# A change to a kernel

A Trainium2 kernel in Tile. Each change is traced through the code before it is run; then its result is given, and at the end why.

## The inputs

From the reference program:

~~~python
D_MODEL = 1024
BATCH = 1
SEQ = 1024
DEPTH = 2
CHUNK = 64
Q_BLOCK = 128
N_EVEN = (DEPTH + 1) // 2
N_ODD = DEPTH // 2
MLA_HEADS = 8
MLA_Q_LORA = 384
MLA_KV_LORA = 256
MLA_NOPE = 64
MLA_ROPE = 32
MLA_V = 64
SB_HEADS = 8
SB_HEAD_DIM = 64
SB_W = SB_HEADS * SB_HEAD_DIM
AB_WIDTH = MLA_HEADS * MLA_V + SB_W
AB_IN = MLA_Q_LORA + MLA_KV_LORA + MLA_ROPE + 3 * SB_W + AB_WIDTH
DIFF_HEADS = 8
DIFF_HEAD_DIM = 64
DIFF_QK = DIFF_HEADS * 2 * DIFF_HEAD_DIM
DIFF_WIDTH = DIFF_HEADS * 2 * DIFF_HEAD_DIM
DIFF_IN = 2 * DIFF_QK + 2 * DIFF_WIDTH
REL_BUCKETS = 32
REL_MAX_DIST = 128
ROPE_THETA = 10000.0
NORM_EPS = 1e-6
SUBLN_EPS = 1e-5
NEG_INF = -1e30
kernel_name = 'hybrid_mla_stickbreak_diffattn_encoder'
_drawn_inputs = setup_inputs
def setup_inputs(seed: int = 0) -> dict:
    key = jax.random.key(seed)
    ks = jax.random.split(key, 24)
    nrm = lambda k, shape, s: jax.random.normal(k, shape, jnp.float32) * s
    D = D_MODEL
    return {
        'x': nrm(ks[0], (BATCH, SEQ, D), 1.0),
        'c': nrm(ks[1], (BATCH, D), 1.0),
        'pos_offset': (jax.random.randint(ks[2], (BATCH,), 0, 64) * CHUNK).astype(jnp.int32),
        'rel_bias_table': nrm(ks[3], (REL_BUCKETS, DIFF_HEADS), 0.5),
        'ada_w': nrm(ks[4], (DEPTH, D, 3 * D), D ** -0.5),
        'ada_b': nrm(ks[5], (DEPTH, 3 * D), 0.01),
        'norm_g': 1.0 + nrm(ks[6], (DEPTH, D), 0.01),
        'final_g': 1.0 + nrm(ks[7], (D,), 0.01),
        'ab_w_in': nrm(ks[8], (N_EVEN, D, AB_IN), D ** -0.5),
        'ab_q_norm_g': 1.0 + nrm(ks[9], (N_EVEN, MLA_Q_LORA), 0.01),
        'ab_kv_norm_g': 1.0 + nrm(ks[10], (N_EVEN, MLA_KV_LORA), 0.01),
        'ab_w_uq': nrm(ks[11], (N_EVEN, MLA_Q_LORA, MLA_HEADS * (MLA_NOPE + MLA_ROPE)), MLA_Q_LORA ** -0.5),
        'ab_w_ukv': nrm(ks[12], (N_EVEN, MLA_KV_LORA, MLA_HEADS * (MLA_NOPE + MLA_V)), MLA_KV_LORA ** -0.5),
        'ab_w_out': nrm(ks[13], (N_EVEN, AB_WIDTH, D), AB_WIDTH ** -0.5),
        'dif_w_in': nrm(ks[14], (N_ODD, D, DIFF_IN), D ** -0.5),
        'dif_lam_q1': nrm(ks[15], (N_ODD, DIFF_HEAD_DIM), 0.1),
        'dif_lam_k1': nrm(ks[16], (N_ODD, DIFF_HEAD_DIM), 0.1),
        'dif_lam_q2': nrm(ks[17], (N_ODD, DIFF_HEAD_DIM), 0.1),
        'dif_lam_k2': nrm(ks[18], (N_ODD, DIFF_HEAD_DIM), 0.1),
        'dif_subln_g': 1.0 + nrm(ks[19], (N_ODD, 2 * DIFF_HEAD_DIM), 0.01),
        'dif_w_out': nrm(ks[20], (N_ODD, DIFF_WIDTH, D), DIFF_WIDTH ** -0.5),
    }
def setup_inputs(seed=0):
    import zlib
    import numpy as np
    out = dict(_drawn_inputs(seed))
    spreads = {}
    factors = {'ada_b': 4.59,
     'norm_g': 8.0,
     'final_g': 34.347,
     'ab_q_norm_g': 8.0,
     'ab_kv_norm_g': 8.0,
     'dif_lam_q1': 4.693,
     'dif_lam_k1': 6.304,
     'dif_lam_q2': 4.985,
     'dif_lam_k2': 8.0,
     'dif_subln_g': 64.0,
     'rel_bias_table': 3.043}
    for name, (base, spread) in spreads.items():
        noise = np.random.default_rng([zlib.crc32(name.encode()), seed]).standard_normal(out[name].shape)
        drawn = base * np.exp(spread * noise) if base else spread * noise
        out[name] = __import__('jax').numpy.asarray(drawn.astype(out[name].dtype))
    for name, factor in factors.items():
        out[name] = (out[name] * factor).astype(out[name].dtype)
    return out
~~~

## The kernel

This version passes the check below. Parts that the changes do not touch are left out, as marked.

~~~python
import math
from contextlib import ExitStack
import numpy as np
import concourse.bass as bass
import concourse.tile as tile
from concourse import mybir
from concourse.masks import make_identity
from concourse._compat import with_exitstack
F32 = mybir.dt.float32
F32R = mybir.dt.float32r
BF16 = mybir.dt.bfloat16
I32 = mybir.dt.int32
AF = mybir.ActivationFunctionType
ALU = mybir.AluOpType
AX = mybir.AxisListType
PSUM = bass.MemoryType.PSUM
DRAM = bass.MemoryType.DRAM
P = 128
D = 1024
S = 1024
KC = D // P
NT = S // P
NB_AB = 22
NEG = -1e30
ORDER = (4, 0, 5, 1, 6, 2, 7, 3)
ORDER_SEQ = (0, 1, 4, 2, 3, 5, 6, 7)
LAM_INIT = 0.8 - 0.6 * math.exp(-0.3)
NREL = 1152
NZB = 4
VB0 = 2
EH = "pool"
EL = "pool"
N_FILL = (3, 3, 2, 3, 2, 3, 4, 4)
QB1 = 3
N_AHEAD = ((0, "vs", 1), (1, "zt", 2), (2, "w_st", 2), (3, "w_st", 2))
SC = "aava"
WLO = ("vec", "vec", "vec", "pool", "pool")
PT1 = 3
MFT = (2, 3)
ZB1 = 2
INV_FREQ = (
# ... lines 42 to 46 left out
BUCKET_STARTS = (
# ... lines 48 to 52 left out
def _two_pi_parts():
    rest = 2.0 * math.pi
    parts = []
    for _ in range(3):
        m, e = math.frexp(rest)
        part = math.ldexp(math.floor(m * 1024.0) / 1024.0, e)
        parts.append(part)
        rest -= part
    parts.append(rest)
    return parts
@with_exitstack
def kernel_body(ctx, tc, a, out):
    nc = tc.nc
    mm = nc.tensor.matmul
    def dma(dst, src):
        dst = dst.bitcast(F32) if dst.dtype == F32R else dst
        src = src.bitcast(F32) if src.dtype == F32R else src
        return nc.sync.dma_start(dst, src)
    const = ctx.enter_context(tc.tile_pool(name="const", bufs=1))
    wpool = ctx.enter_context(tc.tile_pool(name="wpool", bufs=2))
    rpool = ctx.enter_context(tc.tile_pool(name="rpool", bufs=16))
    dram = ctx.enter_context(tc.tile_pool(name="dram", bufs=1, space=DRAM))
    ps_s = ctx.enter_context(tc.tile_pool(name="ps_s", bufs=3, space=PSUM))
    ps_t = ctx.enter_context(tc.tile_pool(name="ps_t", bufs=2, space=PSUM))
    ps_v = ctx.enter_context(tc.tile_pool(name="ps_v", bufs=1, space=PSUM))
    ps_d = ctx.enter_context(tc.tile_pool(name="ps_d", bufs=2, space=PSUM))
    def res(name, dt=F32R):
        return rpool.tile([P, S], dt, name=name, tag="res")
    def s_bank():
        return ps_s.tile([P, 512], F32, name="sc", tag="sc")
    def t_bank():
        return ps_t.tile([P, 512], F32, name="tr", tag="tr")
    def v_bank():
        return ps_v.tile([P, 512], F32, name="pv", tag="pv")
    def d_bank():
        return ps_d.tile([P, 512], F32, name="psd", tag="psd")
    zs_d = dram.tile([4, P, S], F32, name="zs_d")
    yh_d = [dram.tile([8, P, S], F32, name=f"yh{i}_d") for i in range(2)]
    yl_d = [dram.tile([8, P, S], F32, name=f"yl{i}_d") for i in range(2)]
    cqh_d = dram.tile([3, P, S], F32, name="cqh_d")
    cql_d = dram.tile([3, P, S], F32, name="cql_d")
    ckh_d = dram.tile([2, P, S], F32, name="ckh_d")
    ckl_d = dram.tile([2, P, S], F32, name="ckl_d")
    tq_d = dram.tile([2, P, S], F32, name="tq_d")
    rq_d = dram.tile([NT, P], F32, name="rq_d")
    rkv_d = dram.tile([NT, P], F32, name="rkv_d")
    krot_d = dram.tile([P, S], F32, name="krot_d")
    xp_d = dram.tile([S, D], F32, name="xp_d")
    x1_d = dram.tile([S, D], F32, name="x1_d")
    rel_r = dram.tile([8, NREL], F32, name="rel_r")
    rel_d = dram.tile([8, 24, NREL], F32, name="rel_d")
    rin_d = dram.tile([8, NT, P], F32, name="rin_d")
    rst_d = dram.tile([8, NT, P], F32, name="rst_d")
    gate_d = dram.tile([2, D], F32, name="gate_d")
    smalls = const.tile([P, 82], F32, name="smalls")
# ... lines 108 to 110 left out
    identf = const.tile([P, P], F32, name="identf")
    make_identity(nc, identf)
    identb = const.tile([P, P], BF16, name="identb")
    make_identity(nc, identb)
    ones_sq = const.tile([P, P], F32, name="ones_sq")
    nc.gpsimd.memset(ones_sq, 1.0)
    ones = ones_sq[:, 0:1]
    mask_sb = const.tile([P, P], BF16, name="mask_sb")
# ... lines 119 to 121 left out
    mask_ch = const.tile([P, P], BF16, name="mask_ch")
    nc.gpsimd.memset(mask_ch, 0.0)
    nc.gpsimd.memset(mask_ch[0:64, 64:128], NEG)
    modc = [const.tile([P, 16], F32, name=f"modc{i}") for i in range(2)]
    gsc = [const.tile([P, 8], F32, name=f"gsc{i}") for i in range(2)]
    c_act = const.tile([P, 8], F32, name="c_act")
    neglam = const.tile([P, 1], F32, name="neglam")
    subgl = const.tile([P, 1], F32, name="subgl")
    def sub(eng, out_, x_, y_):
        return (nc.vector if eng == "vec" else nc.gpsimd).tensor_tensor(out_, x_, y_, op=ALU.subtract)
    def split(hi, lo, src, eng_hi="act", eng_lo="vec"):
        if eng_hi == "act":
            nc.scalar.copy(hi, src)
        else:
            (nc.vector if eng_hi == "vec" else nc.gpsimd).tensor_copy(hi, src)
        return sub(eng_lo, lo, src, hi.bitcast(F32))
    def wprep(src, n=1024, eng_hi="act", eng_lo="pool", alloc=None):
        st = wpool.tile([P, 1024], F32, name="w_st", tag="w_st")
        dma(st[:, :n], src)
        alloc = alloc or (lambda name: wpool.tile([P, 1024], F32R, name=name, tag=name))
        hi, lo = alloc("w_hi"), alloc("w_lo")
        split(hi[:, :n], lo[:, :n], st[:, :n], eng_hi, eng_lo)
        return hi[:, :n], lo[:, :n]
    def mm3(ps, sh, sl, mh, ml, start, stop):
        mm(ps, sh, mh, start=start, stop=False)
        mm(ps, sh, ml, start=False, stop=False)
        mm(ps, sl, mh, start=False, stop=stop)
    def dense_fm(w, rhs, evac, bank=None):
        wh, wl = (t.rearrange("p (k c) -> p k c", c=P) for t in w)
        nk = len(rhs)
        for half in range(2):
            ps = (bank or d_bank)()
            sl = slice(half * 512, half * 512 + 512)
            for k in range(nk):
                mm3(ps, wh[:, k, :], wl[:, k, :], rhs[k][0][:, sl], rhs[k][1][:, sl], k == 0, k == nk - 1)
            evac(ps, half, sl)
    def rstd_cols(pool, ss, n, scale, eps, name, extra=None, bufs=2):
        h, r, t = (pool.tile([P, n], F32, name=name + x, tag=name + x, bufs=bufs) for x in "hrt")
        if extra is None:
            nc.vector.tensor_scalar(h, ss, scale, eps, op0=ALU.mult, op1=ALU.add)
        else:
            nc.vector.scalar_tensor_tensor(t, extra, eps, extra, op0=ALU.mult, op1=ALU.mult)
            nc.vector.scalar_tensor_tensor(h, ss, scale, t, op0=ALU.mult, op1=ALU.add)
        ri = r.bitcast(I32)
        nc.vector.tensor_scalar(ri, h.bitcast(I32), 1, None, op0=ALU.logical_shift_right)
        nc.vector.tensor_scalar(ri, ri, -1, 0x5F3759DF, op0=ALU.mult, op1=ALU.add)
        nc.vector.tensor_scalar(h, h, -0.5, None, op0=ALU.mult)
        for _ in range(3):
            nc.vector.tensor_mul(t, r, r)
            nc.vector.tensor_mul(t, t, h)
            nc.vector.scalar_tensor_tensor(r, t, 1.5, r, op0=ALU.add, op1=ALU.mult)
        return r
    def row_out(pool, cols, n, dst, bank):
        tr = bank()
        nc.tensor.transpose(tr[0:n, 0:P], cols, identf)
        row = pool.tile([16, P], F32, name="row", tag="row", bufs=2)
        nc.vector.tensor_copy(row[0:n], tr[0:n, 0:P])
        dma(dst, row[0:n])
    def row_bc(src, n):
        o = src.rearrange("(o t) p -> o (t p)", o=1)
        if src.shape[0] == NT:
            return o.to_broadcast([n, S])
        return o.rearrange("o (b x) -> o b x", b=2).to_broadcast([n, 2, 256])
    def cols_bc(dg, cols, bank):
        ps = bank()
        for n in range(4):
            sl = slice(n * P, n * P + P)
            nc.vector.tensor_scalar(dg[:, sl], identf, cols[:, n:n + 1], None, op0=ALU.mult)
            mm(ps[:, sl], ones_sq, dg[:, sl], start=True, stop=True)
        return ps
    def row_sums(tile_of, nt, bank):
        ps = bank()
        for t in range(nt):
            mm(ps[:, t:t + 1], tile_of(t), ones, start=True, stop=True)
        return ps[:, 0:nt]
    def modulate(pool, hT, layer, k, sl, src, eng_hi, eng_lo, tag="hf", bufs=3):
        hf = pool.tile([P, 512], F32, name="hf", tag=tag, bufs=bufs)
        nc.scalar.activation(hf, src, AF.Identity, scale=gsc[layer][:, k:k + 1], bias=modc[layer][:, k:k + 1])
        return split(hT[k][0][:, sl], hT[k][1][:, sl], hf, eng_hi, eng_lo)
    def mod_finish(layer):
        nc.vector.tensor_scalar(gsc[layer], modc[layer][:, 8:16], 1.0, None, op0=ALU.add)
        nc.vector.tensor_mul(gsc[layer], gsc[layer], ng[:, layer * 8:layer * 8 + 8])
    def z_evac(z, func, scale):
        def evac(ps, half, sl):
            nc.scalar.activation(z[:, sl], ps, func, scale=scale)
            if func == AF.Sigmoid:
                nc.vector.tensor_mul(z[:, sl], z[:, sl], ps)
            else:
                nc.vector.scalar_tensor_tensor(z[:, sl], z[:, sl], 1.0, ps, op0=ALU.add, op1=ALU.mult)
        return evac
    def v_evac(vs, scale=None):
        def evac(ps, half, sl):
            if scale is None:
                nc.scalar.copy(vs[:, sl], ps)
            else:
                nc.vector.tensor_mul(vs[:, sl], ps, scale[:, sl])
        return evac
    def v_rows(vs, hi, lo, n):
        for g in range(2):
            tr = t_bank()
            for j in range(4):
                nc.tensor.transpose(tr[:, j * P:(j + 1) * P], vs[:, (4 * g + j) * P:(4 * g + j + 1) * P], identf)
            src = tr.rearrange("p (t e d) -> p t e d", t=4, e=n)
            nc.scalar.copy(hi(g), src)
            sub("vec", lo(g), src, hi(g).bitcast(F32))
    def v_pair(vs, vt):
        v_rows(vs, lambda g: vt[:, 4 * g:4 * g + 4, 0::3, :], lambda g: vt[:, 4 * g:4 * g + 4, 1:3, :], 2)
    def pieces(i):
        L = P * (i + 1)
        if i < 4:
            return [(0, L, max(256, L))]
        return [(0, 512, 512), (512, L - 512, max(256, L - 512))]
    def scores(i, pairs, mask):
        q = slice(i * P, i * P + P)
        got = []
        for lo_, n, nn in pieces(i):
            ps = s_bank()
            diag = mask is not None and lo_ <= i * P < lo_ + n
            for m, (st, mv) in enumerate(pairs):
                mm(ps[:, :nn], st[:, q], mv[:, lo_:lo_ + nn], start=m == 0, stop=not diag and m == len(pairs) - 1)
            if diag:
                mm(ps[:, i * P - lo_:i * P - lo_ + P], identb, mask, start=False, stop=True)
            got.append((ps[:, :n], slice(lo_, lo_ + n)))
        return got
    def transpose_chunk(c, pa, pb):
        tiles = []
        for j in range(c + 1):
            tr = t_bank()
            lo_ = 0 if j < c else P
            if j < c:
# ... lines 252 to 255 left out
            th = pools["pt"].tile([P, 512], F32R, name="pt_h", tag="pt_h")
            tl = pools["pt"].tile([P, 512], F32R, name="pt_l", tag="pt_l")
# ... lines 258 to 263 left out
    def pv_chunk(dst, tiles, passes):
        n = len(tiles)
        for j, tt in enumerate(tiles):
            for m in range(2):
                kb = 2 * j + 1 - m
                ps_ = passes(kb)
                for x, (st, w) in enumerate(ps_):
                    mm(dst, st, tt[w][:, m * 256:m * 256 + 256],
                       start=j == 0 and m == 0 and x == 0,
                       stop=j == n - 1 and m == 1 and x == len(ps_) - 1)
    def run_heads(weights_fn, passes, done, mid=None, seq=False):
        pt = {}
        pv = None
        order, mids, turns = (ORDER_SEQ, (4, 7), (2, 5, 6, 7)) if seq else (ORDER, (3, 7), (2, 3, 6, 7))
        for idx, i in enumerate(order):
# ... lines 279 to 281 left out
            if idx in turns:
# ... lines 283 to 285 left out
                if n % 2 == 0:
                    pv = v_bank()
                tiles = transpose_chunk(c, pt[2 * c], pt[2 * c + 1])
                pv_chunk(pv[:, b * 256:b * 256 + 256], tiles, passes)
                if n % 2 == 1:
                    done(pv, n // 2)
    def w_tile(i):
        if i < 4:
            return pools["pw"].tile([P, 512], F32, name="f0", tag="f0", bufs=2)
        return pools["pw"].tile([P, 1024], F32, name="g0", tag="g0", bufs=3)
    def u_tile(i):
        if i < 4:
            return pools["pu"].tile([P, 514], F32, name="f1", tag="f1", bufs=2)
        return pools["pu"].tile([P, 1026], F32, name="g1", tag="g1", bufs=2)
    def qk_dense(w, hT, b_t, bank=None):
        a_t = pools["qk"].tile([P, S], F32R, name="qk_a", tag="qk_a")
        k_t = pools["qk"].tile([P, S], F32R, name="qk_k", tag="qk_k")
        def evac(ps, half, sl):
            split(a_t[:, sl], k_t[:, sl], ps, "act", "vec")
        dense_fm(w, hT, evac, bank)
        dma(b_t[0:64], k_t[0:64])
        dma(k_t[0:64], a_t[64:128])
        dma(a_t[64:128], a_t[0:64])
        return a_t, b_t, k_t
    def zero_lo(n, pool):
        ts = [pool.tile([P, S], F32R, name=f"qk_b{j}", tag=f"qk_b{j}", bufs=1) for j in range(n)]
        for t_ in ts:
            nc.gpsimd.memset(t_[64:128].bitcast(F32), 0.0)
        return ts
    def half_passes(vt, e):
        st = lambda kb: vt[:, kb, 2 * e:2 * e + 2, :].rearrange("p s d -> p (s d)")
        return lambda kb: [(st(kb), 0), (st(kb), 1)]
    def par_view(ap, par, seq=False):
        if seq:
            return halves(ap[:, 512 * par:512 * par + 512])
        return ap.rearrange("p (b c x) -> p c b x", b=2, c=2)[:, par]
    def halves(ap):
        return ap.rearrange("p (b x) -> p b x", b=2)
    def col(i, seq=False):
        return i if seq else (i // 2) % 2 * 4 + i // 4 * 2 + i % 2
    def put_y(layer, blk, par, y, keep, pool, tag_h, tag_l, bufs):
        if keep is not None:
            split(halves(keep[par][0]), halves(keep[par][1]), y, "act", "vec")
            return
        yh = pool.tile([P, 512], F32R, name="yh", tag=tag_h, bufs=bufs)
        yl = pool.tile([P, 512], F32R, name="yl", tag=tag_l, bufs=bufs)
        split(halves(yh), halves(yl), y, "act", "pool")
        dma(par_view(yh_d[layer][blk], par), halves(yh))
        dma(par_view(yl_d[layer][blk], par), halves(yl))
    def keep_y():
        return [(pools["qk"].tile([P, S], F32R, name="y_h", tag="qk_a")[:, :512],
                 pools["qk"].tile([P, S], F32R, name="y_l", tag="qk_k")[:, :512]) for _ in range(2)]
    def finish_half(pool, pv, par, e, ot, seq=False):
        mine = slice(0, 64) if e == 0 else slice(64, 128)
        other = slice(64, 128) if e == 0 else slice(0, 64)
        cp = pool.tile([P, 512], F32, name="cp", tag="cp", bufs=1)
        nc.scalar.copy(cp[mine], pv[other])
        nc.vector.tensor_tensor(par_view(ot, par, seq)[mine], halves(pv)[mine], halves(cp)[mine], op=ALU.add)
    def load_wo(layer, half, f2s, alloc, gate, eng):
        wo = {}
        for f2 in f2s:
            st = wpool.tile([P, 1024], F32, name="w_st", tag="w_st")
# ... lines 348 to 357 left out
    def load_y(layer, t, f0, n, pool=None):
        yt = []
        for src, nm in ((yh_d[layer], "hi"), (yl_d[layer], "lo")):
            if pool is None:
                y_ = wpool.tile([P, 1024], F32R, name="w_" + nm, tag="w_" + nm)
            else:
                y_ = pool.tile([P, 4 * P], F32R, name="y_" + nm, tag="y_" + nm, bufs=2)
            y_ = y_.rearrange("p (f c) -> p f c", c=P)[:, :n, :]
            dma(y_, src[f0:f0 + n, :, t * P:t * P + P].rearrange("f p c -> p f c"))
            yt.append(y_)
        return {f0 + j: (yt[0][:, j, :], yt[1][:, j, :]) for j in range(n)}
    def rows_of(y2, t, f, seq=False):
        o = col(t, seq) % 4 * P
        return {f: tuple(y_[:, o:o + P] for y_ in y2[col(t, seq) // 4])}
    def cycle_bank():
        cyc[0] += 1
        return (s_bank, s_bank, s_bank, d_bank, d_bank)[cyc[0] % 5]()
    def out_half(ys, wo, fs, x_, xr, bank):
        ps = bank()
        for n, f in enumerate(fs):
            mm3(ps, ys[f][0], ys[f][1], wo[f][0], wo[f][1], n == 0, n == len(fs) - 1)
        nc.vector.tensor_tensor(x_, ps, xr, op=ALU.add)
    def load_gate(pool, layer, half, tag="gate", bufs=1):
        g = pool.tile([P, 512], F32, name="gate", tag=tag, bufs=bufs)
        dma(g, gate_d[layer:layer + 1, half * 512:half * 512 + 512].to_broadcast([P, 512]))
        return g
    pools = {}
    cyc = [0]
    FIN_BANK = (t_bank, s_bank)
    NLD = 6
    hT = [(res(f"h0h{k}"), res(f"h0l{k}")) for k in range(KC)]
    with tc.tile_pool(name="a0", bufs=1, reuse_waits="tile") as a0:
        sgc = a0.tile([P, 8], F32, name="sgc")
        nc.scalar.activation(sgc, c_sb, AF.Sigmoid)
        nc.vector.tensor_mul(c_act, c_sb, sgc)
        cb = a0.tile([P, D], F32, name="cb", tag="cs")
        dma(cb, a["c"].to_broadcast([P, D]))
        csg = a0.tile([P, D], F32, name="csg", tag="junkd")
        nc.scalar.activation(csg, cb, AF.Sigmoid)
        nc.vector.tensor_mul(cb, cb, csg)
        ada_st = {}
        def ada_load(k):
            ada_st[k] = a0.tile([P, 2, D], F32, name="ada_st", tag="ld", bufs=NLD)
            return dma(ada_st[k].rearrange("p i d -> p (i d)"), a["ada_t"][k - 1] if k else a["ada_0"])
        def wide(name, tag):
            return a0.tile([P, S], F32, name=name, tag=tag, bufs=4)
        def x_load(g):
            ts = []
            for t in range(4 * g, 4 * g + 4):
                xt = wide("xt", "ab"[g])
                dma(xt, a["x"][t * P:t * P + P, :])
                ts.append(xt)
            return ts
        def x_norm(xts):
            ss = a0.tile([P, 4], F32, name="ss", tag="ss", bufs=2)
            for j, xt in enumerate(xts):
                junk = a0.tile([P, D], F32, name="junk", tag="junk")
                nc.scalar.activation(junk, xt, AF.Square, accum_out=ss[:, j:j + 1])
            rs = rstd_cols(a0, ss, 4, 1.0 / D, 1e-6, "rc")
            for j, xt in enumerate(xts):
                if SC[j] == "a":
                    nc.scalar.activation(xt, xt, AF.Copy, scale=rs[:, j:j + 1])
                else:
                    last = nc.vector.tensor_scalar(xt, xt, rs[:, j:j + 1], None, op0=ALU.mult)
            return last
        def dots(st):
            m = a0.tile([P, 2], F32, name="adm", tag="adm", bufs=4)
            for n in range(2):
                junk = a0.tile([P, D], F32, name="junkd", tag="junkd")
                nc.vector.tensor_tensor_reduce(junk, st[:, n, :], cb, op0=ALU.mult, op1=ALU.add, scale=1.0, scalar=0.0,
                                               accum_out=m[:, n:n + 1])
            return m
        def ada_block(k):
            m = dots(ada_st[k]) if k else a0_ps
            nc.vector.tensor_tensor(modc[0][:, k::8], m, adab[:, k:16:8], op=ALU.add)
            return nc.vector.scalar_tensor_tensor(gsc[0][:, k:k + 1], modc[0][:, 8 + k:9 + k], 1.0, ng[:, k:k + 1],
                                                  op0=ALU.add, op1=ALU.mult)
        def x_mod(g, k, xts, lo):
            tr = t_bank()
            for j in range(4):
                nc.tensor.transpose(tr[:, j * P:(j + 1) * P], xts[j][:, k * P:(k + 1) * P], identf)
            hf = a0.tile([P, 512], F32, name="hf", tag="hf", bufs=3)
            sl = slice(g * 512, g * 512 + 512)
            nc.scalar.activation(hf, tr, AF.Identity, scale=gsc[0][:, k:k + 1], bias=modc[0][:, k:k + 1])
            hi = nc.scalar.copy(hT[k][0][:, sl], hf)
            return sub(lo, hT[k][1][:, sl], hf, hT[k][0][:, sl].bitcast(F32)), hi
        in_a0 = lambda tag, bufs: (lambda t_: (lambda name: t_[:, 0 if name == "w_hi" else 1, :]))(
            a0.tile([P, 2, 1024], F32R, name="wl", tag=tag, bufs=bufs))
        wl = []
        def w_load(b):
            alloc = (lambda name: wpool.tile([P, 1024], F32R, name=name, tag=name)) if b < 2 else \
                in_a0("acc", 1) if b == 2 else in_a0("ld", NLD)
            hi, lo = alloc("w_hi"), alloc("w_lo")
            st = wpool.tile([P, 1024], F32, name="w_st", tag="w_st") if b < 2 else wide("wst", "b")
            dma(st, a["w0"][16 + b])
            split(hi, lo, st, "act", WLO[b])
            wl.append(tuple(t_.rearrange("p (k c) -> p k c", c=P) for t_ in (hi, lo)))
        x0 = x_load(0)
        ada_load(0)
        a0_ps = v_bank()[:, 0:2]
        st0 = ada_st[0].rearrange("p i d -> p (i d)").rearrange("p (k i c) -> p k i c", i=2, c=P)
        for n in range(2):
            for k in range(KC):
                mm(a0_ps[:, n:n + 1], st0[:, k, n, :], c_act[:, k:k + 1], start=k == 0, stop=k == KC - 1)
        normed = x_norm(x0)
        with tc.issue_after(normed.ins):
            known = ada_block(0)
            x_mod(0, 0, x0, "vec")
            with tc.issue_after(known.ins):
                for b in (0, 1):
                    w_load(b)
# ... lines 469 to 473 left out
        loaded = ada_load(3)
        with tc.issue_after(loaded.ins):
            x1 = x_load(1)
        fb = [s_bank(), s_bank(), s_bank(), d_bank(), d_bank()]
        for k in range(KC):
            if k + 1 < KC:
                known = ada_block(k + 1)
                _, done = x_mod(0, k + 1, x0, "vec")
                if k + 4 < KC:
                    held = ada_load(k + 4)
            if k == 2:
                with tc.issue_after(known.ins), tc.issue_after(done.ins):
                    x_norm(x1)
            for b in range(5):
                mm3(fb[b], wl[b][0][:, k, :], wl[b][1][:, k, :], hT[k][0][:, :512], hT[k][1][:, :512], k == 0, k == KC - 1)
        sqt = {}
        def latent_evac(b, half, ps):
            sl = slice(half * 512, half * 512 + 512)
            if b % 2 == 0:
                sqt[half, b // 2] = wide("lsq", "ab"[half])
            gain, hi_d, lo_d, j = (qg, cqh_d, cql_d, b) if b < 3 else (kvg, ckh_d, ckl_d, b - 3)
            nc.scalar.activation(sqt[half, b // 2][:, b % 2 * 512:b % 2 * 512 + 512], ps, AF.Square)
            lh = a0.tile([P, 512], F32R, name="lat_h", tag="lat_h", bufs=2)
            ll = a0.tile([P, 512], F32R, name="lat_l", tag="lat_l", bufs=2)
            nc.scalar.activation(lh, ps, AF.Copy, scale=gain[:, j:j + 1])
            nc.vector.scalar_tensor_tensor(ll, ps, gain[:, j:j + 1], lh.bitcast(F32), op0=ALU.mult, op1=ALU.subtract)
            dma(hi_d[j][:, sl], lh)
            return dma(lo_d[j][:, sl], ll)
        for k in range(KC):
            ready, _ = x_mod(1, k, x1, "vec")
        for b in range(5):
            latent_evac(b, 0, fb[b])
        for b in range(5):
            ps = (s_bank, d_bank)[b % 2]()
            for k in range(KC):
                mm3(ps, wl[b][0][:, k, :], wl[b][1][:, k, :], hT[k][0][:, 512:], hT[k][1][:, 512:], k == 0, k == KC - 1)
            latent_evac(b, 1, ps)
        with tc.issue_after(ready.ins):
            pos_i = a0.tile([P, 1], I32, name="pos_i")
            dma(pos_i, a["pos"].to_broadcast([P, 1]))
            pos_f = a0.tile([P, 1], F32, name="pos_f")
            nc.vector.tensor_copy(pos_f, pos_i)
            ar = a0.tile([P, S], F32, name="ar", tag="ld", bufs=NLD)
            dma(ar, a["arange"].to_broadcast([P, S]))
            cs = a0.tile([P, S], F32, name="cs", tag="cs")
            nred = a0.tile([P, S], F32, name="nred", tag="junkd")
# ... lines 520 to 526 left out
            nc.vector.tensor_scalar(ar, ar, -3.1415925, None, op0=ALU.max)
            nc.scalar.activation(cs, ar, AF.Sin, scale=cst[:, 3:4])
            lamt = a0.tile([P, 4, 64], F32, name="lamt", tag="ld", bufs=NLD)
            dma(lamt.rearrange("p n d -> p (n d)"), a["lam"].to_broadcast([P, 256]))
            lj = a0.tile([P, 2, 64], F32, name="lj")
            nc.vector.tensor_mul(lj, lamt[:, 0::2, :], lamt[:, 1::2, :])
            le = a0.tile([P, 2], F32, name="le")
# ... lines 534 to 538 left out
        tab = a0.tile([32, 8], F32, name="tab")
        dma(tab, a["tab"])
        rows = a0.tile([8, NREL], F32, name="rows", tag="junk")
        for s3 in range(3):
            cl = slice(s3 * 384, s3 * 384 + 384)
            oh = a0.tile([32, 512], F32, name="oh", tag="hf", bufs=3)
            dma(oh[:, :384], a["onehot"][:, cl])
            ps = t_bank()
            mm(ps[0:8, :384], tab, oh[:, :384], start=True, stop=True)
            nc.scalar.mul(rows[:, cl], ps[0:8, :384], 8.0)
        dma(rel_r, rows)
        gt = a0.tile([P, 16], F32, name="gt")
        def ada_rest():
            bias = adab.rearrange("p (i n) -> p i n", n=8)
            for n in range(2):
                dst, b_ = ((gt, bias[:, 2::3, :]), (modc[1], bias[:, 3:5, :]))[n]
                dst = dst.rearrange("p (i n) -> p i n", n=8)
                for k in range(KC):
                    st = a0.tile([P, 2, D], F32, name="ada_st", tag="ld", bufs=NLD)
                    dma(st.rearrange("p i d -> p (i d)"), a["ada_r"][n, k])
                    nc.vector.tensor_tensor(dst[:, :, k], dots(st), b_[:, :, k], op=ALU.add)
                    yield k
        rest = ada_rest()
        def more(n):
            with tc.issue_after(ready.ins):
                for _ in range(n):
                    next(rest, None)
        def latent_norm(b0, n, row_d):
            part = lambda half, b: sqt[half, b // 2][:, b % 2 * 512:b % 2 * 512 + 512]
            for half in range(2):
                for b in range(b0 + 1, b0 + n):
                    nc.gpsimd.tensor_tensor(part(half, b0), part(half, b0), part(half, b), op=ALU.add)
            ss = row_sums(lambda t: part(t // 4, b0)[:, t % 4 * P:t % 4 * P + P], NT, v_bank)
            r = rstd_cols(a0, ss, NT, 1.0 / (n * P), 1e-6, "rl")
            row_out(a0, r, NT, row_d, v_bank)
        krt = wide("krt", "b")
        def kr_evac(ps, half, sl):
            nc.vector.tensor_mul(krt[:, sl], ps, cs[:, sl])
        latent_norm(0, 3, rq_d)
        latent_norm(3, 2, rkv_d)
        rqb = wide("rqb", "b")
        dma(rqb, row_bc(rq_d, P))
        more(3)
        te = wide("te", "a")
        nc.vector.tensor_copy(te[0:64], rqb[0:64])
        nc.vector.tensor_mul(te[64:128], rqb[64:128], cs[64:128])
        dma(tq_d[0], te)
        to = wide("to", "a")
        nc.vector.tensor_mul(to[0:64], rqb[0:64], cs[0:64])
        nc.vector.tensor_copy(to[64:128], rqb[64:128])
        dma(tq_d[1], to)
        with tc.issue_after(held.ins):
            wkr = wprep(a["w0"][21])
        dense_fm(wkr, hT, kr_evac, s_bank)
        more(2)
        krc = wide("krc", "b")
        for qd in range(4):
            o = qd ^ 1
            nc.scalar.copy(krc[32 * qd:32 * qd + 32], krt[32 * o:32 * o + 32])
        nc.gpsimd.tensor_tensor(krt, krt, krc, op=ALU.add)
        dma(krot_d, krt)
        more(2)
        for h in range(8):
            dma(rel_d[h], rel_r[h:h + 1, :].to_broadcast([24, NREL]))
        for b in range(NZB):
            z = wide("zb", "a")
            with tc.issue_after(held.ins):
                wz = wprep(a["w0"][8 + 4 + b])
            dense_fm(wz, hT, z_evac(z, AF.Sigmoid, 1.0), s_bank)
            dma(zs_d[b], z)
            more(4)
        more(16)
        row_out(a0, gt, 16, gate_d.rearrange("i (n p) -> (i n) p", p=P), t_bank)
        mod_finish(1)
    at0 = ExitStack()
    enter = lambda st, name, bufs, side="left": st.enter_context(
        tc.tile_pool(name=name, bufs=bufs, side=side, reuse_waits="tile"))
    pools["qk"] = enter(at0, "qk0", 2, "right")
    qkp = pools["qk"]
    atb = ExitStack()
    pools["pw"] = enter(atb, "pw0", 2)
    pools["pt"] = enter(atb, "pt0", 3)
    yp = enter(atb, "yp0", 2)
    mp = enter(atb, "mp", 1)
    sbp = ExitStack()
    pools["pu"] = enter(sbp, "pu0", 2)
    zp = enter(sbp, "zp0", 2)
    def v_tiles():
        vs = yp.tile([P, S], F32, name="vs", tag="vs", bufs=1)
        vt = yp.tile([P, NT, 4, 64], F32R, name="vt", tag="vt", bufs=VB0)
        return vs, vt
    qb = zero_lo(2, zp)
    for pr in range(4):
        ot = yp.tile([P, S], F32, name="ot", tag="ot", bufs=1)
        vs, vt = v_tiles()
        qk = [qk_dense(wprep(a["w0"][2 * pr]), hT, qb[0])]
        dense_fm(wprep(a["wv0"][pr]), hT, v_evac(vs))
        v_pair(vs, vt)
        zt = zp.tile([P, S], F32, name="zt", tag="zt")
        for e in range(2):
            a_t, b_t, k_t = qk[e]
            def sb_weights(i):
                L = P * (i + 1)
                u, w = u_tile(i), w_tile(i)
                nc.gpsimd.memset(u[:, L:L + 1], 1.0)
                for ps, sl in scores(i, [(a_t, k_t), (b_t, k_t)], mask_sb):
                    nc.scalar.activation(u[:, sl], ps, AF.Sigmoid, scale=-0.125)
                    nc.scalar.activation(w[:, sl], ps, AF.Sigmoid, scale=0.125)
                ur = u[:, 0:L][:, ::-1]
                nc.vector.tensor_tensor_scan(ur, ur, ur, 1.0, op0=ALU.mult, op1=ALU.bypass)
                nc.vector.tensor_mul(w[:, :L], w[:, :L], u[:, 1:L + 1])
                return w
            run_heads(sb_weights, half_passes(vt, e), lambda pv, par: finish_half(yp, pv, par, e, ot))
            if e == 0:
                qk.append(qk_dense(wprep(a["w0"][2 * pr + 1]), hT, qb[1]))
                dense_fm(wprep(a["w0"][8 + pr]), hT, z_evac(zt, AF.Sigmoid, 1.0))
        if pr < 4 - NZB:
            zm = zp.tile([P, S], F32, name="zt", tag="zt")
            dense_fm(wprep(a["w0"][12 + NZB + pr]), hT, z_evac(zm, AF.Sigmoid, 1.0))
            dma(zs_d[NZB + pr], zm)
        nc.gpsimd.tensor_mul(ot, ot, zt)
        for par in range(2):
# ... lines 661 to 671 left out
    rkv = mp.tile([P, S], F32, name="rkv", tag="rkv")
    dma(rkv, row_bc(rkv_d, P))
    for b in range(3):
        cq.append((res(f"cqh{b}"), res(f"cql{b}")))
# ... lines 676 to 678 left out
    for e in range(2):
        dma(tq[e], tq_d[e])
    kst = [(res(f"ksh{e}"), res(f"ksl{e}")) for e in range(2)]
    rr = (slice(64, 128), slice(0, 64))
    nr = (slice(0, 64), slice(64, 128))
    for half in range(2):
        sl = slice(half * 512, half * 512 + 512)
        kr_t = mp.tile([P, 512], F32, name="kr_t", tag="mq_f", bufs=2)
# ... lines 687 to 689 left out
    wo_alloc = lambda n: wop.tile([P, S], F32R, name=n, tag="wo")
    def rows_part(half, wo, fs, src):
        sl = slice(half * 512, half * 512 + 512)
        for t in range(NT):
            ys = load_y(0, t, fs[0], len(fs), mf)
            xr = mf.tile([P, 512], F32, name="xr", tag="xr", bufs=2)
            dma(xr, src[t * P:t * P + P, sl])
            out_half(ys, wo, fs, xr, xr, d_bank)
            dma(xp_d[t * P:t * P + P, sl], xr)
            yield
    def fill():
        for half in range(2):
            yield from rows_part(half, load_wo(0, half, (2, 3), wo_alloc, load_gate(mf, 0, half, "xr", 2), nc.gpsimd), (4, 5, 6, 7), a["x"])
        yield from rows_part(0, wo_a, (0, 1, 2), xp_d)
    filler = fill()
    y_last = None
    def mla_prep(h):
        pr, e = divmod(h, 2)
        qh_ = qkp.tile([P, S], F32R, name="mq_h", tag="qk_a")
        ql_ = qkp.tile([P, S], F32R, name="mq_l", tag="qk_k")
        def q_evac(ps, half, sl):
            qt = mp.tile([P, 512], F32, name="mq_f", tag="mq_f", bufs=2)
            nc.vector.tensor_mul(qt, ps, tq[e][:, sl])
            split(qh_[:, sl], ql_[:, sl], qt, "act", "pool")
        def kn_evac(ps, half, sl):
            knp = mp.tile([P, 512], F32, name="kn_f", tag="mq_f", bufs=2)
            nc.vector.tensor_mul(knp, ps, rkv[:, sl])
            for e_ in range(2):
                split(kst[e_][0][nr[e_], sl], kst[e_][1][nr[e_], sl], knp[nr[e_]], "act", "pool")
        if e == 0:
            pair["wq"] = wprep(a["wuq"][pr], 768, EH, EL)
        dense_fm([w[:, e * 384:e * 384 + 384] for w in pair["wq"]], cq, q_evac)
        if e == 0:
            pair["ot"] = yp.tile([P, S], F32, name="ot", tag="ot", bufs=1)
            vs, pair["vt"] = v_tiles()
            wkv = wprep(a["wukv"][pr], 512, EH, EL)
            dense_fm([w[:, 0:256] for w in wkv], ck, v_evac(vs, rkv))
            dense_fm([w[:, 256:512] for w in wkv], ck, kn_evac)
            v_pair(vs, pair["vt"])
            pair["zt"] = mf.tile([P, S], F32, name="zt", tag="zt", bufs=1)
            dma(pair["zt"], zs_d[pr])
        return qh_, ql_
    pair = {}
    prep = mla_prep(0)
    for h in range(8):
# ... lines 735 to 743 left out
        lst = mp.tile([P, NT], F32, name="lst", tag="lst", bufs=2)
        lst2 = mp.tile([P, 4], F32, name="lst2", tag="lst2", bufs=2)
        def mla_weights(i):
            w = w_tile(i)
            st = mp.tile([P, 3], F32, name="st", tag="st", bufs=4)
# ... lines 749 to 761 left out
        def mla_mid(par):
            c1 = slice(4 * par, 4 * par + 4)
            rl = mp.tile([P, 4], F32, name="rl", tag="rl", bufs=2)
# ... lines 765 to 767 left out
            elif par == 1:
                nc.vector.tensor_tensor(lst[:, 4:8], lst[:, 4:8], lst2, op=ALU.add)
            nc.vector.reciprocal(rl, lst[:, c1])
            row_out(mp, rl, 4, rin_d[h, c1], t_bank)
            rb = mp.tile([P, 512], F32, name="rb", tag="rb", bufs=1)
            dma(halves(rb)[nr[e]], row_bc(rin_d[h, c1], 64))
            z_ = par_view(zt, par, seq)
            nc.gpsimd.tensor_tensor(z_[nr[e]], halves(rb)[nr[e]], z_[nr[e]], op=ALU.mult)
        def mla_done(pv, par):
            finish_half(yp, pv, par, e, ot, seq)
            if e == 1:
                z_, o_ = par_view(zt, par, seq), par_view(ot, par, seq)
                nc.vector.tensor_tensor(o_, o_, z_, op=ALU.mult)
                put_y(0, pr, par, o_, y_last, yp, "yh", "yl", 1)
# ... lines 782 to 787 left out
    wo_b = load_wo(0, 1, (0, 1), wo_alloc, load_gate(mf, 0, 1, "xr", 2), nc.gpsimd)
    hT = [(res(f"h1h{k}"), res(f"h1l{k}")) for k in range(KC)]
    xs = {}
    ssq = [mp.tile([P, 4], F32, name=f"ss{g}") for g in range(2)]
    def e_load(t):
        ys = load_y(0, t, 0, 3, mf if t % 4 in MFT else None)
        ys.update(rows_of(y_last, t, 3, True))
        return ys
    def e_left(t, bank):
        sl = slice(0, 512)
        out_half(rows_of(y_last, t, 3, True), wo_a, (3,), xs[t][:, sl], xs[t][:, sl], bank)
    def e_right(t, ys, bank):
        sl = slice(512, 1024)
        out_half(ys, wo_b, (0, 1, 2, 3), xs[t][:, sl], xs[t][:, sl], bank)
    def e_square(t, junk):
        dma(x1_d[t * P:t * P + P, :], xs[t])
        nc.scalar.activation(junk, xs[t], AF.Square, accum_out=ssq[t // 4][:, t % 4:t % 4 + 1])
    def e_norm(pool, ts):
        g, j = divmod(ts[0], 4)
        n = len(ts)
        rs = rstd_cols(pool, ssq[g][:, j:j + n], n, 1.0 / D, 1e-6, f"rd{n}", bufs=1)
        for t in ts:
            r = rs[:, t - ts[0]:t - ts[0] + 1]
            if t % 2:
                nc.scalar.activation(xs[t], xs[t], AF.Copy, scale=r)
            else:
                nc.vector.tensor_scalar(xs[t], xs[t], r, None, op0=ALU.mult)
    def e_mod(g, ks, bank, *hf):
        for k in ks:
            tr = bank()
            for j in range(4):
                nc.tensor.transpose(tr[:, j * P:(j + 1) * P], xs[4 * g + j][:, k * P:(k + 1) * P], identf)
            modulate(hf[0], hT, 1, k, slice(g * 512, g * 512 + 512), tr, "vec", "pool" if k % 2 else "vec", *hf[1:])
    xs[0] = yp.tile([P, D], F32, name="x1_0", tag="vs", bufs=1)
    xv = yp.tile([P, 2, D], F32, name="x1_v", tag="vt", bufs=VB0)
    xs[1], xs[2] = xv[:, 0, :], xv[:, 1, :]
    xs[3] = mp.tile([P, D], F32, name="x1_3", tag="rkv")
    junk = wpool.tile([P, 1024], F32, name="junk", tag="w_st")
# ... lines 826 to 834 left out
    with tc.tile_pool(name="c0", bufs=1, reuse_waits="tile") as c0:
        junk = c0.tile([P, D], F32, name="junk")
        e_norm(c0, range(4))
        for t in range(4, 8):
            xs[t] = c0.tile([P, D], F32, name=f"x1_{t}")
            dma(xs[t], xp_d[t * P:t * P + P, :])
            e_right(t, ys[t], s_bank)
        for t in range(4, 8):
            e_left(t, s_bank)
            e_square(t, junk)
        e_mod(0, range(KC), d_bank, c0)
        e_norm(c0, range(4, 7))
        e_norm(c0, range(7, 8))
        e_mod(1, range(KC), t_bank, c0)
    at0.close()
    at1 = ExitStack()
# ... lines 851 to 859 left out
    for h in range(8):
        bank = s_bank if h == 0 else d_bank
        comps = []
        for c in range(2):
            comps.append(qk_dense(wprep(a["w1"][2 * h + c]), hT, qb[nq % QB1], bank))
            nq += 1
            if c == 0:
                vs = yp.tile([P, S], F32, name="vs", tag="vs")
                dense_fm(wprep(a["wv1"][h]), hT, v_evac(vs), bank)
                zt = yp.tile([P, S], F32, name="zt", tag="zt", bufs=ZB1)
                dense_fm(wprep(a["w1"][16 + h]), hT, z_evac(zt, AF.Tanh, 0.5), bank)
        v_t = yp.tile([P, NT, 2, 128], F32R, name="v_t", tag="v_t")
        v_rows(vs, lambda g: v_t[:, 4 * g:4 * g + 4, 0:1, :], lambda g: v_t[:, 4 * g:4 * g + 4, 1:2, :], 1)
        tz = yp.tile([P, S], F32, name="tz", tag="tz")
        rel = rel_d[h]
        dma(tz, bass.AP(tensor=rel.tensor, offset=rel.offset + 127, ap=[[NREL - 16, 8], [NREL - 1, 16], [1, S]]))
        nc.gpsimd.memset(tz[0:64, 960:1024], NEG)
        lst = yp.tile([P, NT], F32, name="lst", tag="lst", bufs=2)
        lst2 = yp.tile([P, 4], F32, name="lst2", tag="lst2", bufs=2)
        fin = []
        seq = h == 7
        def diff_weights(i):
            L = P * (i + 1)
            c1 = col(i, seq)
            st = yp.tile([P, 10], F32, name="st", tag="st", bufs=4)
# ... lines 885 to 903 left out
        rb = yp.tile([P, S], F32, name="rb", tag="rb")
        if h == 7:
            y_last = keep_y()
        def diff_finish(pars):
            n, c0_ = 4 * len(pars), 4 * pars[0]
            bank = v_bank if h < 7 else FIN_BANK[pars[0]]
            ss = row_sums(lambda c: fin[pars[c // 4]][:, c % 4 * P:c % 4 * P + P], n, bank)
            r = rstd_cols(yp, ss, n, 1.0 / P, 1e-5, f"rf{n}", extra=lst[:, c0_:c0_ + n])
            if h == 7:
                z_ = par_view(zt, pars[0], seq)
                nc.vector.tensor_tensor(z_, z_, halves(cols_bc(rb[:, 512 * pars[0]:512 * pars[0] + 512], r, bank)), op=ALU.mult)
                put_y(1, h, pars[0], z_, y_last, yp, "ov", "sq", 2)
                return
            row_out(yp, r, n, rst_d[h, c0_:c0_ + n], bank)
            for par in pars:
                dma(par_view(rb, par), row_bc(rst_d[h, 4 * par:4 * par + 4], P))
                z_ = par_view(zt, par)
                nc.gpsimd.tensor_tensor(z_, z_, par_view(rb, par), op=ALU.mult)
                put_y(1, h, par, z_, None, yp, "ov", "sq", 2)
        def diff_done(pv, par):
            ov = yp.tile([P, 512], F32, name="ov", tag="ov", bufs=2)
            nc.scalar.copy(ov, pv)
            sq = yp.tile([P, 512], F32, name="sq", tag="sq", bufs=2)
# ... lines 927 to 940 left out
    for pair_ in (N_AHEAD[0:2], N_AHEAD[2:4]):
        ys = {}
        for t, tag, bufs in pair_:
            ys[t] = load_y(1, t, 0, 6)
            ahead[t] = (wpool if tag == "w_st" else yp).tile([P, D], F32, name="xa", tag=tag, bufs=bufs)
# ... lines 946 to 951 left out
    with tc.tile_pool(name="e0", bufs=1, reuse_waits="tile") as e0:
        fg = e0.tile([P, D], F32, name="fg")
        dma(fg, a["final_g"].to_broadcast([P, D]))
        for t in range(NT):
            if t in ahead:
                xr, f0 = ahead[t], 6
            else:
                f0 = 0
                xr = e0.tile([P, D], F32, name="xr", tag="xr", bufs=4)
# ... lines 961 to 963 left out
            xn = e0.tile([P, D], F32, name="xn", tag="xn", bufs=3)
            ss = e0.tile([P, 2], F32, name="ss", tag="ss", bufs=2)
            junk = e0.tile([P, D], F32, name="junk", tag="junk", bufs=1)
            for half in range(2):
                sl = slice(half * 512, half * 512 + 512)
                out_half(ys, wo[half], range(f0, 8), xn[:, sl], xr[:, sl], d_bank if t in ahead else cycle_bank)
                nc.scalar.activation(junk[:, sl], xn[:, sl], AF.Square, accum_out=ss[:, half:half + 1])
            s1 = e0.tile([P, 1], F32, name="s1", tag="s1", bufs=2)
            nc.vector.tensor_tensor(s1, ss[:, 0:1], ss[:, 1:2], op=ALU.add)
            r = rstd_cols(e0, s1, 1, 1.0 / D, 1e-6, "rg")
            for half in range(2):
                sl = slice(half * 512, half * 512 + 512)
# ... lines 976 to 978 left out
def _layout(inputs):
    f = {k: np.asarray(v) for k, v in inputs.items()}
    def blk(w):
        k = w.shape[0] // P
        return w.reshape(k, P, w.shape[1]).transpose(1, 0, 2).reshape(P, -1)
    def wo_blk(w):
        return w.reshape(4, 2, P, 2, 512).transpose(3, 0, 2, 1, 4).reshape(2, 4, P, 1024)
    def cols(v):
        return v.reshape(-1, P).T
    def rows(w):
        return w.transpose(2, 3, 1, 0).reshape(8, P, 2 * D)
# ... lines 990 to 995 left out
    blocks += [np.concatenate([kr, sw(kr), kr, sw(kr)], axis=1)]
    w0 = np.stack([blk(b) for b in blocks])
    wv0 = np.stack([blk(vs[:, b * P:b * P + P]) for b in range(4)])
    uq = f["ab_w_uq"][0].reshape(384, 8, 96)
# ... lines 1000 to 1025 left out
    arrays = {
# ... lines 1027 to 1033 left out
        "smalls": np.concatenate([cols(f["c"][0]), cst, cols(f["ada_b"][0]), cols(f["ada_b"][1]), cols(f["norm_g"][0]),
                                  cols(f["norm_g"][1]), cols(f["ab_q_norm_g"][0]), cols(f["ab_kv_norm_g"][0]),
                                  cols(f["dif_subln_g"][0])], axis=1),
        "w0": w0, "wv0": wv0, "wuq": wuq, "wukv": wukv, "wo0": wo_blk(f["ab_w_out"][0]),
        "w1": np.stack(b1), "wv1": np.stack([blk(v[:, P * i:P * i + P]) for i in range(8)]),
        "wo1": wo_blk(f["dif_w_out"][0]),
# ... lines 1040 to 1043 left out
def kernel(**inputs):
    import concourse.bacc as bacc
    from concourse.bass_utils import run_bass_kernel_spmd
    arrays = _layout(inputs)
    nc = bacc.Bacc("TRN2", target_bir_lowering=False, num_devices=1)
    aps = {}
    for name, arr in arrays.items():
        aps[name] = nc.dram_tensor(f"in_{name}_dram", arr.shape, mybir.dt.from_np(arr.dtype), kind="ExternalInput").ap()
    out = nc.dram_tensor("out_0_dram", (S, D), F32, kind="ExternalOutput").ap()
    with tile.TileContext(nc, schedule_with_timeline_sim=True) as tc:
        kernel_body(tc, aps, out)
    r = run_bass_kernel_spmd(nc, [{f"in_{n}_dram": arr for n, arr in arrays.items()}], core_ids=[0])
    return np.asarray(r.results[0]["out_0_dram"]).reshape(1, S, D)
~~~

## The check

Each version is built for the chip and then run in the instruction-level simulator with its race detector on. The run must end, and the outputs must be finite and agree with the reference within bounds. A version can fail by a data race, a semaphore race, a deadlock, NaN or inf, wrong values, a read of memory that it has not written, or a refusal by the build. The simulator fills memory that was never written with NaN and refuses most reads of bytes that still belong to an earlier tile. Tile gives a tile its slot at its first write; tiles of one tag take their slots in the order in which the code first writes them, while other ready work may be reordered; a deadlock over slots is found when the kernel is built.

## Change 1, to the kernel above

~~~diff
--- before.py
+++ after.py
@@ -145,7 +145,7 @@
     def mm3(ps, sh, sl, mh, ml, start, stop):
         mm(ps, sh, mh, start=start, stop=False)
         mm(ps, sh, ml, start=False, stop=False)
-        mm(ps, sl, mh, start=False, stop=stop)
+        return mm(ps, sl, mh, start=False, stop=stop)
     def dense_fm(w, rhs, evac, bank=None):
         wh, wl = (t.rearrange("p (k c) -> p k c", c=P) for t in w)
         nk = len(rhs)
@@ -153,8 +153,9 @@
             ps = (bank or d_bank)()
             sl = slice(half * 512, half * 512 + 512)
             for k in range(nk):
-                mm3(ps, wh[:, k, :], wl[:, k, :], rhs[k][0][:, sl], rhs[k][1][:, sl], k == 0, k == nk - 1)
+                last = mm3(ps, wh[:, k, :], wl[:, k, :], rhs[k][0][:, sl], rhs[k][1][:, sl], k == 0, k == nk - 1)
             evac(ps, half, sl)
+        return last
     def rstd_cols(pool, ss, n, scale, eps, name, extra=None, bufs=2):
         h, r, t = (pool.tile([P, n], F32, name=name + x, tag=name + x, bufs=bufs) for x in "hrt")
         if extra is None:
@@ -563,52 +564,57 @@
             with tc.issue_after(ready.ins):
                 for _ in range(n):
                     next(rest, None)
-        def latent_norm(b0, n, row_d):
+        def latent_norm(b0, n):
             part = lambda half, b: sqt[half, b // 2][:, b % 2 * 512:b % 2 * 512 + 512]
             for half in range(2):
                 for b in range(b0 + 1, b0 + n):
                     nc.gpsimd.tensor_tensor(part(half, b0), part(half, b0), part(half, b), op=ALU.add)
             ss = row_sums(lambda t: part(t // 4, b0)[:, t % 4 * P:t % 4 * P + P], NT, v_bank)
-            r = rstd_cols(a0, ss, NT, 1.0 / (n * P), 1e-6, "rl")
-            row_out(a0, r, NT, row_d, v_bank)
+            return rstd_cols(a0, ss, NT, 1.0 / (n * P), 1e-6, "rl")
         krt = wide("krt", "b")
         def kr_evac(ps, half, sl):
             nc.vector.tensor_mul(krt[:, sl], ps, cs[:, sl])
-        latent_norm(0, 3, rq_d)
-        latent_norm(3, 2, rkv_d)
-        rqb = wide("rqb", "b")
-        dma(rqb, row_bc(rq_d, P))
-        more(3)
-        te = wide("te", "a")
-        nc.vector.tensor_copy(te[0:64], rqb[0:64])
-        nc.vector.tensor_mul(te[64:128], rqb[64:128], cs[64:128])
-        dma(tq_d[0], te)
-        to = wide("to", "a")
-        nc.vector.tensor_mul(to[0:64], rqb[0:64], cs[0:64])
-        nc.vector.tensor_copy(to[64:128], rqb[64:128])
-        dma(tq_d[1], to)
+        def z_block(b):
+            z = wide("zb", "a")
+            with tc.issue_after(held.ins):
+                wz = wprep(a["w0"][8 + 4 + b])
+            last = dense_fm(wz, hT, z_evac(z, AF.Sigmoid, 1.0), s_bank)
+            dma(zs_d[b], z)
+            return last
         with tc.issue_after(held.ins):
             wkr = wprep(a["w0"][21])
-        dense_fm(wkr, hT, kr_evac, s_bank)
-        more(2)
+        last = dense_fm(wkr, hT, kr_evac, s_bank)
         krc = wide("krc", "b")
         for qd in range(4):
             o = qd ^ 1
             nc.scalar.copy(krc[32 * qd:32 * qd + 32], krt[32 * o:32 * o + 32])
         nc.gpsimd.tensor_tensor(krt, krt, krc, op=ALU.add)
         dma(krot_d, krt)
-        more(2)
+        with tc.issue_after(last.ins):
+            rq, rkv = latent_norm(0, 3), latent_norm(3, 2)
+        more(8)
+        z_block(0)
+        last = z_block(1)
+        with tc.issue_after(last.ins):
+            row_out(a0, rq, NT, rq_d, v_bank)
+            row_out(a0, rkv, NT, rkv_d, v_bank)
+        more(8)
         for h in range(8):
             dma(rel_d[h], rel_r[h:h + 1, :].to_broadcast([24, NREL]))
-        for b in range(NZB):
-            z = wide("zb", "a")
-            with tc.issue_after(held.ins):
-                wz = wprep(a["w0"][8 + 4 + b])
-            dense_fm(wz, hT, z_evac(z, AF.Sigmoid, 1.0), s_bank)
-            dma(zs_d[b], z)
-            more(4)
-        more(16)
-        row_out(a0, gt, 16, gate_d.rearrange("i (n p) -> (i n) p", p=P), t_bank)
+        last = z_block(2)
+        rqb = wide("rqb", "b")
+        dma(rqb, row_bc(rq_d, P))
+        te = wide("te", "b")
+        nc.vector.tensor_copy(te[0:64], rqb[0:64])
+        nc.vector.tensor_mul(te[64:128], rqb[64:128], cs[64:128])
+        dma(tq_d[0], te)
+        to = wide("to", "b")
+        nc.vector.tensor_mul(to[0:64], rqb[0:64], cs[0:64])
+        nc.vector.tensor_copy(to[64:128], rqb[64:128])
+        dma(tq_d[1], to)
+        last = z_block(3)
+        with tc.issue_after(last.ins):
+            row_out(a0, gt, 16, gate_d.rearrange("i (n p) -> (i n) p", p=P), t_bank)
         mod_finish(1)
     at0 = ExitStack()
     enter = lambda st, name, bufs, side="left": st.enter_context(
~~~

### Trace

1. The diff, hunk by hunk.
- `mm3` and `dense_fm` return their last matmul; no instruction changes.
- `latent_norm` drops `row_out` and returns its `rstd_cols` result (tags `rlh`, `rlr`, `rlt`, bufs=2).
- `z_block` wraps the old z loop body (tag "a", `w_st`/`w_hi`/`w_lo`, `s_bank`, `zs_d`).
- The kr dense and `krc` (tag "b") move ahead of `latent_norm`.
- Both `latent_norm` calls go under `issue_after(last.ins)`; the results are `rq`, `rkv`.
- The `more` calls become 8 + 8.
- The two `row_out` calls (`v_bank`, tag `row`, `rq_d`, `rkv_d`) follow `z_block(1)`.
- `rqb`, `te`, `to` follow `z_block(2)`; `te` and `to` change from tag "a" to "b".
- The gate `row_out` goes under `issue_after` of `z_block(3)`.

2. Does `ada_rest` still finish? It yields 2 × KC = 16 times, each `yield k` coming after the write to `dst[:, :, k]`. The old calls summed to 39, the surplus absorbed by `next(rest, None)`. The first `more(8)` writes `gt` for k = 0..7, the second `modc[1]` for k = 0..7. Both precede `row_out(a0, gt, ...)` and `mod_finish(1)`, so all 16 columns of each are written.

3. Are `rq` and `rkv` both live with enough slots? `rlr` has bufs=2 and exactly two tiles; `rlh` and `rlt` likewise two. No third tile asks for these tags. The name `rkv` is rebound later by `rkv = mp.tile(...)`, before `mla_prep` runs. The single `pv` bank goes ss(q), ss(kv), tr(rq), tr(rkv); each ss has one reader, the first `tensor_scalar` of `rstd_cols`, so the bank frees at once.

4. Tag "b" (bufs=4, all [P, S] F32), in order of first write: x1 ×4, then `wst` for b = 2, 3, 4 (the `w_load` calls for these lie in left-out lines 469 to 473, so their place relative to x1 is not printed), then `sqt[1,0]`, `sqt[1,1]`, `sqt[1,2]` from `wide("lsq", "ab"[half])` at b = 0, 2, 4. The x1 and `wst` tiles are finished by `x_mod` and `split`. The three `sqt[1,*]` stay live until `latent_norm` reads them: `sqt[1,0]` holds parts 0, 1; `sqt[1,1]` parts 2, 3; `sqt[1,2]` part 4. One slot of four remains.

5. In the passing order, `krt = wide("krt", "b")` is created early but first written in `kr_evac`, after `latent_norm` and after `dma(rqb, ...)`. The `sqt` tiles are released by readers that depend on nothing later, so `rqb`, `krt` and `krc` each find a slot.

6. In the new order `krt` is first written by `nc.vector.tensor_mul(krt[:, sl], ps, cs[:, sl])` and takes the fourth slot. Then `nc.scalar.copy(krc[0:32], krt[32:64])` needs a fifth. The holders are `sqt[1,0..2]` and `krt`. `krt` is not free until `tensor_tensor(krt, krt, krc)` and `dma(krot_d, krt)` finish, which need `krc`. So `krc` must take a slot from a `sqt[1,*]` tile, whose readers are written later in the code. The question is whether those readers depend on `krc`.

7. The readers. In `latent_norm(0, 3)`, GpSimd adds part 1 and part 2 into part 0 for each half, then eight `row_sums` matmuls read part 0. In `latent_norm(3, 2)`, GpSimd adds part 4 into part 3, then matmuls read part 3. `sqt[1,2]` has one reader, the GpSimd add of part(1,4), whose data inputs are the `Square` activations of `latent_evac`, all earlier in code than the `krc` copies on ScalarE. `sqt[1,0]` frees after the matmuls of the first call. `issue_after(last.ins)` ties instructions on the engine of `last`, TensorE, behind the final kr matmul; that matmul needs `wkr`, `hT` and an `sc` bank, none of which involves `krc`. `kr_evac` needs `cs` and the `krt` slot, both available. No data edge leads from `krc` to any reader of `sqt`.

8. Does queue order close a cycle? On GpSimd `tensor_tensor(krt, krt, krc)` stands in code before the `latent_norm` adds. If the queue were filled in code order it would block them: the Trainium skill, PSUM — Partial Sum Buffer, states that the ScalarE, VectorE and GpSimd queues are strict FIFO. Tile, however, chooses the queue order and may place other ready work first; first writes within one tag keep code order. The `krt + krc` add is not ready while `krc` lacks a slot, whereas the adds are ready and write tiles that already own slots. The first writes they lead to are on tags `pv` and `rl*`, which have no unfinished predecessor. The next first write on "b" after `krc` is `rqb`, far later. So the adds run, `sqt[1,2]` frees, `krc` is written. The cycle stays open.

9. Later tiles of "b". `rqb`, `te`, `to` need three slots at most together: `rqb` lives until the last copy into `to`. By then the `sqt` tiles, `krt` and `krc` have only readers earlier in code. `dma(rqb, row_bc(rq_d, P))` follows `row_out(a0, rq, NT, rq_d, v_bank)` in code, on a DRAM pool tile, so the read is ordered behind its write. `te` and `to` are written on both partition halves before their DMAs.

10. Tag "a": `sqt[0,0..2]` hold three slots, released by `latent_norm`. z0 takes the fourth; z1, z2, z3 take slots freed by earlier code. Removing `te` and `to` lowers the pressure. No tag or shape is new, so SBUF use is unchanged.

11. The `cs` tag has one slot, shared by `cb` and `cs`, while `dots` reads `cb` in `ada_rest` after `cs` is written. That would be a cycle if both tiles shared one slot: `cs` waits for the last `dots`. Following it: `krt` needs `cs`, `cs` needs all 16 `dots`, which need `ld` and `junkd` slots. `nred` on `junkd` (one slot) is first written before those junk tiles, and `ar` on `ld` is read by the `Sin` into `cs`; the readers of `nred` lie in left-out lines 520 to 526. With `nred` consumed before the `Sin`, the `dots` need only `ld` slots (6, `ar` holding one), `adm` and `cb`. In both versions `more` comes after `cs` in code, and the `dots` depend on neither `krt` nor tag "b". The consequence for step 7: `kr_evac` may be late, holding `sc` banks, but `last` needs only two of three banks, and the `dots` need no PSUM. `krc` and the z blocks are delayed, not blocked.

12. The added order edges. The transposes of `rq`, `rkv` follow the last matmul of z1; that matmul needs `sc` banks, freed by `kr_evac` or by the z blocks' own evacuations, none depending on `pv` or `row`. The gate transpose follows z3, which needs nothing from `tr`. The `row` tag (bufs=2) sees rq, rkv, gt in turn, each released by its DMA. `wprep` slots cycle in unchanged fashion: kr, then z0..z3.

13. Values. Every instruction keeps its operands; `rq` is [P, 8] as before, and `rkv_d` and `tq_d` are written before their later loads.

14. Weighing. No certain fault was found. The riskiest point is `nc.scalar.copy(krc[...])` asking for a fifth "b" slot; it is closed by the GpSimd add in `latent_norm(3, 2)`, the only reader of `sqt[1,2]`, which depends on nothing from `krc`. If the scheduler fails to reorder there, or around the late `cs` slot, the failure would be a deadlock at build. The forecast is a pass.

Verdict before the run: it passes the check (chance of passing: 66 in 100).

### Result

The version passed the check.

## Why change 1 passed

A near version deadlocked:

~~~text
DeadlockException: Deadlock detected!
Tile cs_815 (needed by I-827, InstActivation from kernel.py::528) is waiting for a slot of tag 'cs' (without tag= or offset=, a tile's tag is its name) of pool 'a0' (bufs=1); all of that tag's slots are held by cb_149.
Tile ada_st_1110 (needed by I-1111, InstDMACopy from kernel.py::70) is waiting for a slot of tag 'ld' of pool 'a0' (bufs=6); all of that tag's slots are held by ada_st_1001, ada_st_1016, ada_st_1024, ada_st_1102, ada_st_993, ar_813.
[cut]
~~~

From that version to this one (the hunks that bear on the fault; 3 others are left out):

~~~diff
--- before.py
+++ after.py
@@ -561,8 +562,8 @@
         rest = ada_rest()
         def more(n):
-            with tc.issue_after(turned.ins):
+            with tc.issue_after(ready.ins):
                 for _ in range(n):
                     next(rest, None)
-        def latent_norm(b0, n, row_d):
+        def latent_norm(b0, n):
             part = lambda half, b: sqt[half, b // 2][:, b % 2 * 512:b % 2 * 512 + 512]
             for half in range(2):
@@ -570,27 +571,18 @@
                     nc.gpsimd.tensor_tensor(part(half, b0), part(half, b0), part(half, b), op=ALU.add)
             ss = row_sums(lambda t: part(t // 4, b0)[:, t % 4 * P:t % 4 * P + P], NT, v_bank)
-            r = rstd_cols(a0, ss, NT, 1.0 / (n * P), 1e-6, "rl")
-            row_out(a0, r, NT, row_d, v_bank)
+            return rstd_cols(a0, ss, NT, 1.0 / (n * P), 1e-6, "rl")
         krt = wide("krt", "b")
-        turned = None
         def kr_evac(ps, half, sl):
-            nonlocal turned
-            turned = nc.vector.tensor_mul(krt[:, sl], ps, cs[:, sl])
+            nc.vector.tensor_mul(krt[:, sl], ps, cs[:, sl])
+        def z_block(b):
+            z = wide("zb", "a")
+            with tc.issue_after(held.ins):
+                wz = wprep(a["w0"][8 + 4 + b])
+            last = dense_fm(wz, hT, z_evac(z, AF.Sigmoid, 1.0), s_bank)
+            dma(zs_d[b], z)
+            return last
         with tc.issue_after(held.ins):
             wkr = wprep(a["w0"][21])
-        dense_fm(wkr, hT, kr_evac, s_bank)
-        latent_norm(0, 3, rq_d)
-        latent_norm(3, 2, rkv_d)
-        rqb = wide("rqb", "b")
-        dma(rqb, row_bc(rq_d, P))
-        te = wide("te", "a")
-        nc.vector.tensor_copy(te[0:64], rqb[0:64])
-        nc.vector.tensor_mul(te[64:128], rqb[64:128], cs[64:128])
-        dma(tq_d[0], te)
-        to = wide("to", "a")
-        nc.vector.tensor_mul(to[0:64], rqb[0:64], cs[0:64])
-        nc.vector.tensor_copy(to[64:128], rqb[64:128])
-        dma(tq_d[1], to)
-        more(2)
+        last = dense_fm(wkr, hT, kr_evac, s_bank)
         krc = wide("krc", "b")
         for qd in range(4):
~~~

The tightest place is the one-slot tag "cs", shared by `cb` and `cs`. The `Sin` activation that first writes `cs` can get the slot only after every reader of `cb` has finished, and those include all 16 `dots` in `ada_rest`. The rule comes from the code and the message: nothing in `more` may be ordered behind a reader of `cs`.

The near version had `with tc.issue_after(turned.ins):` in `more`, where `turned` is `nc.vector.tensor_mul(krt[:, sl], ps, cs[:, sl])`. That queued the VectorE `dots` behind a reader of `cs`, so `cs` waits for `cb`, `cb` for the `dots`, the `dots` for `turned`, and `turned` for `cs`. The message shows it: `cs_815` waits for the slot held by `cb_149`, and `ada_st_1110` waits on "ld", whose 6 slots are held by `ar_813` (read by the stuck `Sin`) and five `ada_st` tiles whose readers never start. The build found the cycle, so no program existed.

This version keeps `with tc.issue_after(ready.ins):`, as the passing kernel does. `ready` is the last `sub` of `x_mod(1, k, x1, "vec")`, which needs nothing from `cs`. The new `issue_after(last.ins)` blocks wrap only `latent_norm` and `row_out`, and both `more(8)` calls stand outside them. The fifth "b" slot for `krc` comes from a `sqt[1,*]` tile, whose readers do not need `krc`.

On a chip. No chip run of this version is shown, and a pass in the simulator leaves that open.

The trace in hindsight. Step 11 decided it: the `dots` do not depend on `krt`; they depend on tag "b" through `ready`, which needs the earlier x1 tiles. Its sentence "That would be a cycle if both tiles shared one slot" is false: `cb` and `cs` do share one slot, as the message shows, and in the near version the cycle arises because the `dots` are ordered behind a reader of `cs`. It did not name `issue_after(ready.ins)` as the line that keeps this so. Step 7 is false in "`kr_evac` needs `cs` and the `krt` slot, both available": `cs` gets its slot only after all 16 `dots`, which step 11 corrected. The counts hold: 3+2+2+16+16 = 39 old calls, 16 yields. Step 4 rested on left-out lines for the `wst` loads and has their order wrong: lines 469 to 473 stand before `x1 = x_load(1)`, so the `wst` tiles are written before x1, which does not change its count of free slots. Step 11 rested on left-out readers of `nred`. Step 8 rested on the scheduler placing the ready GpSimd adds ahead of the `krt + krc` add; the pass settles that doubt and the late `cs` slot for this build.

To carry over. When a change moves code or adds `issue_after` edges around a tag whose slot is still held by an earlier tile, list that tile's remaining readers and check that none is ordered behind a reader of the tile waiting for the slot.
